# Band attention: value products moved two head pairs behind the scores, with an issue order on the tensor engine

A Trainium2 kernel in Tile, reviewed for correctness before it was run.

## The reference

~~~python
import jax, jax.numpy as jnp
from jax import lax
import numpy as np
D_MODEL = 2048
BATCH = 1
SEQ = 256
DEPTH = 1
CHUNK = 64
HG_HEADS = 8
HG_DK = 128
HG_DV = 128
HG_WIDTH = HG_HEADS * HG_DV
AT_HEADS = 16
AT_DH = 64
AT_WIDTH = AT_HEADS * AT_DH
LEFT_CHUNKS = 8
BAND = (LEFT_CHUNKS + 1) * CHUNK
REL_CLIP = 256
N_REL = 2 * REL_CLIP + 1
D_FF = 4 * D_MODEL
N_BRANCH = 2
EPS = 1e-6
D_IN = 4 * HG_WIDTH + 3 * AT_WIDTH + N_BRANCH * D_MODEL
SPLIT_POINTS = (HG_WIDTH, 2 * HG_WIDTH, 3 * HG_WIDTH, 4 * HG_WIDTH,
                4 * HG_WIDTH + AT_WIDTH, 4 * HG_WIDTH + 2 * AT_WIDTH, 4 * HG_WIDTH + 3 * AT_WIDTH)
kernel_name = "hybrid_hgrn2_chunkattn_gated_block"
def rms_norm(x, w):
    xf = x.astype(jnp.float32)
    y = xf * lax.rsqrt(jnp.mean(xf * xf, axis=-1, keepdims=True) + EPS)
    return (y * w.astype(jnp.float32)).astype(x.dtype)
def hgrn2_scan(q, k, v, log_g):
    B, H, T, DK = q.shape
    DV = v.shape[-1]
    nc = T // CHUNK
    def to_chunks(a):
        return a.reshape(B, H, nc, CHUNK, a.shape[-1]).transpose(2, 0, 1, 3, 4)
    causal = jnp.tril(jnp.ones((CHUNK, CHUNK), dtype=bool))
    def step(S, inp):
        qc, kc, vc, gc = inp
        b = jnp.cumsum(gc, axis=2)
        o_inter = jnp.einsum('bhtk,bhkv->bhtv', qc * jnp.exp(b), S)
        diff = b[:, :, :, None, :] - b[:, :, None, :, :]
        decay = jnp.exp(jnp.where(causal[:, :, None], diff, -jnp.inf))
        scores = jnp.einsum('bhtk,bhtsk,bhsk->bhts', qc, decay, kc)
        o_intra = jnp.einsum('bhts,bhsv->bhtv', scores, vc)
        b_last = b[:, :, -1:, :]
        S_new = jnp.exp(b_last[:, :, 0, :])[..., None] * S + jnp.einsum(
            'bhsk,bhsv->bhkv', kc * jnp.exp(b_last - b), vc)
        return S_new, o_inter + o_intra
    S0 = jnp.zeros((B, H, DK, DV), jnp.float32)
    _, o = lax.scan(step, S0, (to_chunks(q), to_chunks(k), to_chunks(v), to_chunks(log_g)))
    return o.transpose(1, 2, 0, 3, 4).reshape(B, H, T, DV)
def chunk_band_attention(q, k, v, rel_bias):
    B, H, T, Dh = q.shape
    nc = T // CHUNK
    pad = LEFT_CHUNKS * CHUNK
    kp = jnp.pad(k, ((0, 0), (0, 0), (pad, 0), (0, 0)))
    vp = jnp.pad(v, ((0, 0), (0, 0), (pad, 0), (0, 0)))
    idx = (jnp.arange(nc) * CHUNK)[:, None] + jnp.arange(BAND)[None, :]
    kb = kp[:, :, idx, :]
    vb = vp[:, :, idx, :]
    qc = q.reshape(B, H, nc, CHUNK, Dh)
    valid = idx >= pad
    t = jnp.arange(CHUNK)
    j = jnp.arange(BAND)
    rel = t[:, None] + pad - j[None, :]
    rel_idx = jnp.clip(rel, -REL_CLIP, REL_CLIP) + REL_CLIP
    bias = rel_bias[:, rel_idx].astype(jnp.float32)
    s = jnp.einsum('bhnqd,bhnkd->bhnqk', qc, kb).astype(jnp.float32) * (Dh ** -0.5) + bias[:, None]
    s = jnp.where(valid[:, None, :], s, -jnp.inf)
    p = jax.nn.softmax(s, axis=-1).astype(v.dtype)
    o = jnp.einsum('bhnqk,bhnkd->bhnqd', p, vb)
    return o.reshape(B, H, T, Dh)
def mixer_block(u, w_in, lb, hg_norm_w, rel_bias, w_branch_a, w_branch_b, w_out):
    B, T, _ = u.shape
    z = u @ w_in
    hq, hf, hi, hg, aq, ak, av, gates = jnp.split(z, SPLIT_POINTS, axis=-1)
    def to_heads(a, h):
        return a.reshape(B, T, h, -1).transpose(0, 2, 1, 3)
    f = jax.nn.sigmoid(hf.astype(jnp.float32))
    g = lb + (1.0 - lb) * f
    log_g = jnp.log(g)
    kk = 1.0 - g
    q = jax.nn.silu(hq.astype(jnp.float32)) * (HG_DK ** -0.5)
    o = hgrn2_scan(to_heads(q, HG_HEADS), to_heads(kk, HG_HEADS),
                   to_heads(hi.astype(jnp.float32), HG_HEADS), to_heads(log_g, HG_HEADS))
    o = o.transpose(0, 2, 1, 3)
    o = rms_norm(o, hg_norm_w) * jax.nn.silu(hg.reshape(B, T, HG_HEADS, HG_DV).astype(jnp.float32))
    y_a = o.reshape(B, T, HG_WIDTH).astype(u.dtype)
    ya = chunk_band_attention(to_heads(aq, AT_HEADS), to_heads(ak, AT_HEADS),
                              to_heads(av, AT_HEADS), rel_bias)
    y_b = ya.transpose(0, 2, 1, 3).reshape(B, T, AT_WIDTH)
    gate_a, gate_b = jnp.split(jax.nn.sigmoid(gates), 2, axis=-1)
    merged = gate_a * (y_a @ w_branch_a) + gate_b * (y_b @ w_branch_b)
    return merged @ w_out
def setup_inputs(seed: int = 0) -> dict:
    key = jax.random.key(seed)
    ks = jax.random.split(key, 13)
    f32 = jnp.float32
    x = jax.random.normal(ks[0], (BATCH, SEQ, D_MODEL), f32)
    w_in = jax.random.normal(ks[1], (DEPTH, D_MODEL, D_IN), f32) * D_MODEL ** -0.5
    lb_logits = jax.random.normal(ks[2], (DEPTH + 1, HG_WIDTH), f32)
    hg_norm_w = 1.0 + 0.02 * jax.random.normal(ks[3], (DEPTH, HG_DV), f32)
    rel_bias = 0.1 * jax.random.normal(ks[4], (DEPTH, AT_HEADS, N_REL), f32)
    w_branch_a = jax.random.normal(ks[5], (DEPTH, HG_WIDTH, D_MODEL), f32) * HG_WIDTH ** -0.5
    w_branch_b = jax.random.normal(ks[6], (DEPTH, AT_WIDTH, D_MODEL), f32) * AT_WIDTH ** -0.5
    w_out = jax.random.normal(ks[7], (DEPTH, D_MODEL, D_MODEL), f32) * D_MODEL ** -0.5
    norm_mix_w = 1.0 + 0.02 * jax.random.normal(ks[8], (DEPTH, D_MODEL), f32)
    norm_mlp_w = 1.0 + 0.02 * jax.random.normal(ks[9], (DEPTH, D_MODEL), f32)
    w_up = jax.random.normal(ks[10], (DEPTH, D_MODEL, D_FF), f32) * D_MODEL ** -0.5
    w_down = jax.random.normal(ks[11], (DEPTH, D_FF, D_MODEL), f32) * D_FF ** -0.5
    norm_final_w = 1.0 + 0.02 * jax.random.normal(ks[12], (D_MODEL,), f32)
    return {"x": x, "w_in": w_in, "lb_logits": lb_logits, "hg_norm_w": hg_norm_w,
            "rel_bias": rel_bias, "w_branch_a": w_branch_a, "w_branch_b": w_branch_b,
            "w_out": w_out, "norm_mix_w": norm_mix_w, "norm_mlp_w": norm_mlp_w,
            "w_up": w_up, "w_down": w_down, "norm_final_w": norm_final_w}
def reference(x, w_in, lb_logits, hg_norm_w, rel_bias, w_branch_a, w_branch_b, w_out,
              norm_mix_w, norm_mlp_w, w_up, w_down, norm_final_w):
    lb_all = jnp.cumsum(jax.nn.softmax(lb_logits.astype(jnp.float32), axis=0), axis=0)
    h = x
    for l in range(DEPTH):
        h = h + mixer_block(rms_norm(h, norm_mix_w[l]), w_in[l], lb_all[l], hg_norm_w[l],
                            rel_bias[l], w_branch_a[l], w_branch_b[l], w_out[l])
        u = rms_norm(h, norm_mlp_w[l])
        h = h + jnp.square(jax.nn.relu(u @ w_up[l])) @ w_down[l]
    return rms_norm(h, norm_final_w)
_drawn_inputs = setup_inputs
def setup_inputs(seed=0):
    import zlib
    import numpy as np
    out = dict(_drawn_inputs(seed))
    spreads = {}
    factors = {'hg_norm_w': 21.624,
     'rel_bias': 44.645,
     'norm_mix_w': 5.431,
     'norm_mlp_w': 14.59,
     'norm_final_w': 24.835}
    for name, (base, spread) in spreads.items():
        noise = np.random.default_rng([zlib.crc32(name.encode()), seed]).standard_normal(out[name].shape)
        drawn = base * np.exp(spread * noise) if base else spread * noise
        out[name] = __import__('jax').numpy.asarray(drawn.astype(out[name].dtype))
    for name, factor in factors.items():
        out[name] = (out[name] * factor).astype(out[name].dtype)
    return out
~~~

## The kernel before

This version passed the check below.

Parts that the change does not touch are left out, as marked.

~~~python
from contextlib import ExitStack
import concourse.bass as bass
import concourse.tile as tile
from concourse import mybir
from concourse._compat import with_exitstack
from concourse.masks import make_identity
F32 = mybir.dt.float32
F32R = mybir.dt.float32r
I32 = mybir.dt.int32
AF = mybir.ActivationFunctionType
ALU = mybir.AluOpType
AX = mybir.AxisListType
PSUM = bass.MemoryType.PSUM
P = 128
T = 256
NM = T // P
D = 2048
KD = D // P
FF = 8192
NC = 512
CH = 64
EPS = 1e-6
HG = 1024
DK = 128
NH = 4
NEG = -1e30
LN_MIN = 2.0 ** -64
C_HQ, C_HF, C_AQ, C_AK, C_GA, C_GB = 0, HG, 2 * HG, 3 * HG, 4 * HG, 4 * HG + D
C_HI, C_HG, C_AV = 0, HG, 2 * HG
# ... lines 30 to 42 left out
):
# ... lines 44 to 46 left out
    const = ctx.enter_context(tc.tile_pool(name="const", bufs=1))
    apool = ctx.enter_context(tc.tile_pool(name="apool", bufs=8))
    small = ctx.enter_context(tc.tile_pool(name="small", bufs=4))
    wpool = ctx.enter_context(tc.tile_pool(name="wpool", bufs=1))
    ps_cms = [tc.tile_pool(name=n, bufs=2, space=PSUM) for n in ("ps_acc", "ps_tp", "ps_sm")]
    ps_acc, ps_tp, ps_sm = [cm.__enter__() for cm in ps_cms]
    vt = const.tile([P, 48], F32, name="vt")
    nc.scalar.dma_start(vt, cols)
    wmix, wmlp = vt[:, 0:16], vt[:, 16:32]
    ident = const.tile([P, P], F32, name="ident")
    make_identity(nc, ident)
    ones = const.tile([P, 1], F32, name="ones")
    nc.gpsimd.memset(ones, 1.0)
    warm = const.tile([P, P], F32, name="warm")
    ps_warm = ps_sm.tile([P, P], F32, name="ps_warm", tag="sm")
# ... lines 62 to 65 left out
    mhalf = const.tile([P, 32], F32, name="mhalf")
    nc.gpsimd.memset(mhalf[:, 0:4], -0.5)
    room = small.tile([P, 88], F32, name="room", tag="room", bufs=1)
    nc.gpsimd.memset(room, 0.0)
    casts, marks = [], []
    def split(hi, lo, src, copy=None):
        casts[:] = [(copy or nc.scalar.copy)(hi, src)]
        return nc.vector.tensor_tensor(lo, src, hi.bitcast(F32), op=ALU.subtract)
    def rsqrt(dst, ssq, n, width):
        ms = small.tile([P, width], F32, name="ms", tag=f"ms{width}")
        nc.vector.tensor_scalar(ms, ssq, 1.0 / n, EPS, op0=ALU.mult, op1=ALU.add)
        nc.gpsimd.tensor_tensor(dst, ms, mhalf[:, :width], op=ALU.pow)
    def new_act(what):
        return apool.tile([P, 4, 2, T], F32R, name=f"act_{what}", tag="act")
    def transpose4(src, what):
        tp = turns_in.tile([P, 4, P], F32, name=f"tp_{what}", tag="tp")
# ... lines 82 to 84 left out
    def weights(w, n0, nkt, ncols, what, pieces=None, kt0=0, beside=0):
# ... lines 86 to 88 left out
        for k0 in range(0, nkt, half):
            raw, wh, wl = (wpool.tile([P, 2 * NC], d, name=f"{t}_{what}_{k0}", tag=t, bufs=n).rearrange("p (a n) -> p a n", n=ncols)
# ... lines 91 to 93 left out
            while a < half:
# ... lines 95 to 97 left out
                with tc.high_priority(offset=2000):
                    split(wh[:, a:a + n], wl[:, a:a + n], raw[:, a:a + n], nc.vector.tensor_copy if n == 1 and not beside else None)
                for j in range(a, a + n):
                    yield k0 + j, wh[:, j, :], wl[:, j, :]
                a += n
    def new_acc(what):
        return ps_acc.tile([P, 2, NC], F32, name=f"acc_{what}", tag="acc")
    def mm3(acc, hi, lo, wh, wl, first, last):
        nc.tensor.matmul(acc, hi, wh, start=first, stop=False, skip_group_check=True)
        nc.tensor.matmul(acc, hi, wl, start=False, stop=False, skip_group_check=True)
        nc.tensor.matmul(acc, lo, wh, start=False, stop=last, skip_group_check=True)
    def lhs_of(lhs, kt, m):
        return [lhs[kt // 4][:, kt % 4, u, m * P:(m + 1) * P] for u in range(2)]
# ... lines 111 to 131 left out
    def mm_t(acc, rhs, nkt, kt, wh, wl):
        r = rhs[kt // 4][:, kt % 4]
        last = kt == nkt - 1
        def high():
            for cb in range(2):
                nc.tensor.matmul(acc[:, cb, :], wh[:, cb * P:(cb + 1) * P], r.rearrange("p u t -> p (u t)"),
                                 start=kt == 0, stop=last)
        def low():
            for cb in range(2):
                nc.tensor.matmul(acc[:, cb, 0:T], wl[:, cb * P:(cb + 1) * P], r[:, 0, :], start=False, stop=False)
        for f in (low, high) if last else (high, low):
            f()
    def add_parts(dst, acc):
        with tc.high_priority(offset=2000):
            nc.scalar.copy(dst, acc[:, :, T:])
            nc.vector.tensor_tensor(dst, acc[:, :, 0:T], dst, op=ALU.add)
    hpool_cm = tc.tile_pool(name="hpool", bufs=1, reuse_waits="tile")
    hp = hpool_cm.__enter__()
    def h2(what, bufs=10):
        return hp.tile([P, 2, T], F32, name=what, tag="h2", bufs=bufs)
# ... lines 152 to 157 left out
    xsq = small.tile([P, NM], F32, name="xsq", tag="xsq", bufs=1)
    def squares(m):
        xr = apool.tile([P, D], F32, name=f"xr{m}", tag="act")
# ... lines 161 to 163 left out
    for kt, n in zip(starts, steps):
        c, a = kt // 4, kt % 4
        xw = h2(f"xw{kt}")[:, :n]
        nc.sync.dma_start(xw, x_t[:, kt:kt + n, :])
        with tc.high_priority(offset=2000):
            for j in range(n):
                g, hi = wmix[:, kt + j:kt + j + 1], xT[c][:, a + j, 0, :]
                if kt < 2:
                    nc.vector.tensor_scalar(hi, xw[:, j, :], g, None, op0=ALU.mult)
                else:
                    nc.scalar.activation(hi, xw[:, j, :], AF.Copy, scale=g)
# ... lines 175 to 180 left out
    def rows(factors, what):
        wide = hp.tile([P, NM, P], F32, name=f"wide_{what}", tag="wide", bufs=1)
        nc.vector.tensor_copy(wide, bc(factors, 2, P))
        tp = ps_tp.tile([P, NM, P], F32, name=f"tp_{what}", tag="tp")
        for m in range(NM):
            nc.tensor.transpose(tp[:, m, :], wide[:, m, :], ident)
        r = const.tile([P, T], F32, name=f"rows_{what}")
        nc.vector.tensor_copy(r, tp.rearrange("p m t -> p (m t)"))
        return r
    l0, l1 = vt[:, 32:40], vt[:, 40:48]
    lb = const.tile([P, 8], F32, name="lb")
    omlb = const.tile([P, 8], F32, name="omlb")
    lm = const.tile([P, 8], F32, name="lm")
    e01 = const.tile([P, 2, 8], F32, name="e01")
# ... lines 195 to 208 left out
    LEVELS = (2, 8, 32)
    mask1 = hp.tile([P, 64], F32, name="mask1")
    band(mask1, [[-2, 64]], 1)
    masks = hp.tile([P, len(LEVELS), 192], F32, name="masks")
# ... lines 213 to 216 left out
    reset = hp.tile([P, 2 * T], F32, name="reset")
    nc.gpsimd.memset(reset, 1.0)
    nc.gpsimd.memset(reset.rearrange("p (c t) -> p c t", t=CH)[:, :, 0:1], 0.0)
    hgw = hp.tile([P, DK], F32, name="hgw")
    nc.gpsimd.dma_start(hgw, bass.AP(tensor=hg_norm_w.tensor, offset=hg_norm_w.offset, ap=[[0, P], [1, DK]]))
    c128 = const.tile([P, 2, 4], F32, name="c128")
    nc.gpsimd.memset(c128, 1.0)
# ... lines 224 to 229 left out
    rstd = const.tile([P, NM], F32, name="rstd")
    rsqrt(rstd, xsq, D, NM)
    rstd_t = rows(rstd, "rstd")
    rstd8_t = const.tile([P, T], F32, name="rstd8_t")
    nc.vector.tensor_scalar(rstd8_t, rstd_t, 0.125, None, op0=ALU.mult)
    f1, z1 = h2("f1"), h2("zq1")
    add_parts(f1, acc_f1)
    add_parts(z1, gemm_t(xT, w_in_t, C_HQ + T, KD, "hq1"))
    def z_t(col, what, dst, factor, acc=None):
        add_parts(dst, acc or gemm_t(xT, w_in_t, col, KD, what))
        nc.vector.tensor_tensor(dst, dst, bc(factor, 1, 2), op=ALU.mult)
        return dst
    def hf_pair(u, f):
# ... lines 243 to 249 left out
        nc.vector.tensor_scalar(kk, f, -1.0, 1.0, op0=ALU.mult, op1=ALU.add)
        nc.vector.tensor_scalar(f, f, LN_MIN, None, op0=ALU.max)
        lg = h2(f"lg{u}")
        nc.scalar.activation(lg, f, AF.Ln)
# ... lines 254 to 257 left out
    def hq_pair(u, z, g):
# ... lines 259 to 261 left out
        q = hp.tile([P, 2, NM, 192], F32, name=f"q{u}", tag="q", bufs=2)
# ... lines 263 to 268 left out
    def v_chunk(g):
        acc = gemm(xT, w_in_n, C_HI + g * NC, KD, f"hi{g}")
        vs = []
        for m in range(NM):
            v = hp.tile([P, NC], F32, name=f"v{g}{m}", tag="tok", bufs=7)
            nc.scalar.activation(v, acc[:, m, :], AF.Copy, scale=rstd[:, m:m + 1])
            vs.append(v)
        return vs
    def hg_chunk(g):
        acc = gemm(xT, w_in_n, C_HG + g * NC, KD, f"hg{g}")
        gws = []
        for m in range(NM):
            s = hp.tile([P, NC], F32, name=f"gw{g}{m}", tag="tok", bufs=7)
# ... lines 282 to 284 left out
            nc.vector.tensor_tensor(s3, s3, bc(hgw, 1, NH), op=ALU.mult)
            gws.append(s)
        return gws
    def hgrn_scores(n, made):
        kk, b, q = made["kk"], made["b"], made["q"]
        sd = hp.tile([P, 2, NM, P], F32, name=f"sd{n}", tag="sd", bufs=2)
        so = hp.tile([P, 2, P], F32, name=f"so{n}", tag="so", bufs=2)
        held = {}
        def diagonal():
            for h in range(2):
                ps = ps_sm.tile([P, NM, 192], F32, name=f"ps{n}_1{h}", tag="sm")
                for m in range(NM):
                    nc.tensor.matmul(ps[:, m, :], kk[:, h, m * P:(m + 1) * P], q[:, h, m, :], start=True, stop=True)
                nc.vector.tensor_tensor(sd[:, h], ps[:, :, 0:P], bc(ident, 1, NM), op=ALU.mult)
                nc.vector.copy_predicated(sd[:, h].rearrange("p m (j u) -> p m j u", u=2)[:, :, :, 1],
                                          bc(mask1.bitcast(I32), 1, NM), ps[:, :, P:])
        def factors(i, B):
# ... lines 302 to 305 left out
            el = hp.tile([P, npar, 4, B], F32, name=f"el{n}_{B}", tag="e", bufs=2)
            nc.vector.tensor_tensor(el, bc(end, 3, B), bv, op=ALU.subtract)
            nc.scalar.activation(el, el, AF.Exp)
            er = hp.tile([P, npar, 4, B], F32, name=f"er{n}_{B}", tag="e", bufs=2)
            rr = hp.tile([P, npar, 4], F32, name=f"rr{n}_{B}", tag=f"rr{B}", bufs=2)
# ... lines 311 to 321 left out
            kl = hp.tile([P, npar, 4, B], F32, name=f"kl{n}_{B}", tag="kl", bufs=3)
            nc.vector.tensor_tensor(kl, blocks(kk), el, op=ALU.mult)
            qr = hp.tile([P, npar, 6, B], F32, name=f"qr{n}_{B}", tag="qr", bufs=2)
# ... lines 325 to 330 left out
        def level(i, B):
# ... lines 332 to 334 left out
            for h in range(2):
                ps = ps_sm.tile([P, NM, 192], F32, name=f"ps{n}_{B}{h}", tag="sm")
                for m in range(NM):
                    a = 2 * h + m
                    nc.tensor.matmul(ps[:, m, :], klf[:, a * P:(a + 1) * P], qrf[:, a * 192:(a + 1) * 192],
                                     start=True, stop=True)
                dst = sd[:, h].rearrange("p m (n w) -> p m n w", w=4 * B)
                src = ps.rearrange("p m (n w) -> p m n w", w=6 * B)
# ... lines 343 to 346 left out
        def factors128():
# ... lines 348 to 351 left out
            d128 = small.tile([P, 2, 4], F32, name=f"d128{n}", tag="d128", bufs=2)
# ... lines 353 to 358 left out
            kc = hp.tile([P, 2, 4, 32], F32, name=f"kc{n}", tag="kc", bufs=1)
            nc.vector.tensor_tensor(kc, heads(kl)[:, :, 0], bc(c128, 3, 32), op=ALU.mult)
            ql = hp.tile([P, 2, 4, 32], F32, name=f"ql{n}", tag="ql", bufs=1)
# ... lines 362 to 364 left out
        def level128():
            kc, ql = held["128"]
            ps = ps_sm.tile([P, 2, P], F32, name=f"ps{n}_128", tag="sm")
            for h in range(2):
                nc.tensor.matmul(ps[:, h, :], kc[:, h].rearrange("p v b -> p (v b)"),
                                 ql[:, h].rearrange("p v b -> p (v b)"), start=True, stop=True)
            nc.scalar.copy(so, ps)
        f = [lambda i=i, B=B: factors(i, B) for i, B in enumerate(LEVELS)]
# ... lines 373 to 378 left out
    def hgrn_out(g, h0, sc, vs, gws):
        sd, so = sc
        n = f"{g}{h0}"
        hi, lo = ya[g][:, :, 0, :], ya[g][:, :, 1, :]
        os = []
        def outputs(m):
            po = ps_sm.tile([P, 2, DK], F32, name=f"po{n}{m}", tag="sm")
            for h in range(2):
                c = slice((h0 + h) * DK, (h0 + h + 1) * DK)
                if m:
                    nc.tensor.matmul(po[:, h, :], so[:, h, :], vs[0][:, c], start=True, stop=False)
                nc.tensor.matmul(po[:, h, :], sd[:, h, m, :], vs[m][:, c], start=m == 0, stop=True)
            o = hp.tile([P, 2, DK], F32, name=f"o{n}{m}", tag="o", bufs=4)
            sq = hp.tile([P, 2, DK], F32, name=f"osq{n}{m}", tag="osq", bufs=1)
            s2 = small.tile([P, 2], F32, name=f"os{n}{m}", tag="os")
            nc.scalar.activation(sq, po, AF.Square)
            nc.vector.tensor_reduce(s2, sq, axis=AX.X, op=ALU.add)
            ro = small.tile([P, 2], F32, name=f"ro{n}{m}", tag="ro")
            rsqrt(ro, s2, DK, 2)
            for h in range(2):
                c = slice((h0 + h) * DK, (h0 + h + 1) * DK)
                nc.vector.scalar_tensor_tensor(o[:, h, :], po[:, h, :], ro[:, h:h + 1], gws[m][:, c],
                                               op0=ALU.mult, op1=ALU.mult)
            os.append(o)
        def finish(m):
            tp = ps_tp.tile([P, 2, P], F32, name=f"tpo{n}{m}", tag="tp")
            for h in range(2):
                nc.tensor.transpose(tp[:, h, :], os[m][:, h, :], ident)
            with tc.high_priority(offset=2000):
                split(hi[:, h0:h0 + 2, m * P:(m + 1) * P], lo[:, h0:h0 + 2, m * P:(m + 1) * P], tp)
        return [lambda m=m: outputs(m) for m in range(NM)], [lambda m=m: finish(m) for m in range(NM)]
    def fq(u):
# ... lines 411 to 423 left out
        return made, decay, query
    def scores(n, made, gap, first=None, between=()):
        sc = []
        steps = []
        def one(i):
            if not i:
                out, fs = hgrn_scores(n, made)
                sc.extend(out)
                steps.extend(fs)
            steps[i]()
        todo = [(gap if i or first is None else first, lambda i=i: one(i)) for i in range(8)]
        for at, f in between:
            todo.insert(at, (gap, f))
        later(*todo)
        return sc
    def group(g, s0, s1, vs, gws, gap, gap2):
        parts = {}
        def outputs(h0, sc, m):
            if not m:
                parts[h0] = hgrn_out(g, h0, sc, vs, gws)
            parts[h0][0][m]()
        later(*[(gap, lambda h0=h0, sc=sc, m=m: outputs(h0, sc, m)) for h0, sc in ((0, s0), (2, s1)) for m in range(NM)])
        return [(gap2, lambda h0=h0, m=m: parts[h0][1][m]()) for h0 in (0, 2) for m in range(NM)]
    ya += [new_act(f"ya{g}") for g in range(2)]
    a0, a1 = fq(0), fq(1)
    a0[1]()
    a0[2]()
    s0 = scores(0, a0[0], 5, 13, ((5, a1[1]), (8, a1[2])))
    vs0 = v_chunk(0)
    s1 = scores(1, a1[0], 4)
    gws0 = hg_chunk(0)
    turns0 = group(0, s0, s1, vs0, gws0, 4, 3)
    a2 = fq(2)
    later((3, a2[1]), (3, a2[2]), *turns0)
    s2 = scores(2, a2[0], 4)
    a3 = fq(3)
    later((3, a3[1]), (3, a3[2]))
    vs1 = v_chunk(1)
    s3 = scores(3, a3[0], 4)
    gws1 = hg_chunk(1)
    later(*group(1, s2, s3, vs1, gws1, 2, 2))
    acc_q = [gemm_t(xT, w_in_t, C_AQ + i * T, KD, f"aq0{i}") for i in range(2)]
    while behind:
        tick(9)
    hpool_cm.__exit__(None, None, None)
    tk = ctx.enter_context(tc.tile_pool(name="tokens", bufs=1, reuse_waits="tile"))
    xp = ctx.enter_context(tc.tile_pool(name="xpool", bufs=1, reuse_waits="tile"))
    bpool_cm = tc.tile_pool(name="bpool", bufs=1, reuse_waits="tile")
    bp = bpool_cm.__enter__()
    ps_cms.pop().__exit__(None, None, None)
    ps_cms.append(tc.tile_pool(name="ps_sc", bufs=1, space=PSUM, reuse_waits="tile"))
    ps_sc = ps_cms[-1].__enter__()
    yb = []
    TOK = 11
    def qk_chunk(col, what, factor, acc=None):
        return z_t(col, what, bp.tile([P, 2, T], F32, name=f"{what}T", tag="qk", bufs=6), factor, acc)
    def attn_pair(g, pr, qT, kT):
        sc = ps_sc.tile([P, 2, NC], F32, name=f"s{g}{pr}", tag="sc")
        with tc.high_priority(offset=2000):
            for d, q, k in ((slice(0, P), slice(0, P), slice(0, P)), (slice(P, 3 * P), slice(P, T), slice(0, T))):
                for j in range(2):
                    r = slice(64 * j, 64 * j + 64)
                    nc.tensor.matmul(sc[:, j, d], qT[r, q], kT[r, k], start=True, stop=True)
        return [attn_head(g * 8 + 2 * pr + j, sc[:, j, 0:3 * P]) for j in range(2)]
    def attn_head(hd, ps):
        bias = bp.tile([P, T], F32, name=f"bias{hd}", tag="bias", bufs=3)
        rb = rel_bias[hd]
        nc.gpsimd.dma_start(bias, bass.AP(tensor=rb.tensor, offset=rb.offset + P + 1, ap=[[1, P], [1, T]]))
        nc.gpsimd.memset(bias[0:CH, 0:CH], NEG)
        s = bp.tile([P, 3 * P], F32, name=f"sb{hd}", tag="s", bufs=2)
        nc.vector.tensor_tensor(s[:, 0:P], ps[:, 0:P], rev(bias[:, 0:P]), op=ALU.add)
        nc.vector.tensor_tensor(s[:, P:], ps[:, P:], rev(bias), op=ALU.add)
        mx = small.tile([P, 2], F32, name=f"mx{hd}", tag="mx")
        nc.vector.tensor_reduce(mx[:, 0:1], s[:, 0:P], axis=AX.X, op=ALU.max, negate=True)
        nc.vector.tensor_reduce(mx[:, 1:2], s[:, P:], axis=AX.X, op=ALU.max, negate=True)
        sums = small.tile([P, 2], F32, name=f"sum{hd}", tag="sums")
        nc.scalar.activation(s[:, 0:P], s[:, 0:P], AF.Exp, bias=mx[:, 0:1], accum_out=sums[:, 0:1])
        nc.scalar.activation(s[:, P:], s[:, P:], AF.Exp, bias=mx[:, 1:2], accum_out=sums[:, 1:2])
        rs = small.tile([P, 2], F32, name=f"rs{hd}", tag="rs")
        nc.vector.reciprocal(rs, sums)
        nc.vector.tensor_scalar(s[:, 0:P], s[:, 0:P], rs[:, 0:1], None, op0=ALU.mult)
        nc.vector.tensor_scalar(s[:, P:], s[:, P:], rs[:, 1:2], None, op0=ALU.mult)
        tp = ps_tp.tile([P, 3, P], F32, name=f"tpp{hd}", tag="tp")
        for i in range(3):
            nc.tensor.transpose(tp[:, i, :], s[:, i * P:(i + 1) * P], ident)
        pt = bp.tile([P, 3, P], F32, name=f"pt{hd}", tag="pt", bufs=4)
        nc.scalar.copy(pt, tp)
        return pt
    def attn_values(g, pr, pts, vs):
        hi, lo = yb[g][:, :, 0, :], yb[g][:, :, 1, :]
        po = ps_tp.tile([P, T], F32, name=f"pa{g}{pr}", tag="tp")
        with tc.high_priority(offset=2000):
            for i, src, dst in ((0, slice(0, 2), slice(0, T)), (1, slice(2, 3), slice(P, T))):
                for j, pt in ((1, pts[1]), (0, pts[0])):
                    r = slice(64 * j, 64 * j + 64)
                    nc.tensor.matmul(po[r, dst], vs[i][:, P * pr + 64 * j:P * pr + 64 * j + 64], pt[:, src, :].rearrange("p a t -> p (a t)"),
                                     start=i == 0, stop=i == 1, skip_group_check=True)
        split(hi[:, pr, :], lo[:, pr, :], po)
    def token(what, pool=None):
        if pool is not None:
            return pool.tile([P, NC], F32, name=what, tag="t2", bufs=8)
        return tk.tile([P, NC], F32, name=what, tag="t", bufs=TOK)
    def sigmoid(gate, acc, m):
        with tc.high_priority(offset=2000):
            nc.scalar.activation(gate, acc, AF.Sigmoid, scale=rstd[:, m:m + 1])
        return gate
    def fours(t):
        return t.rearrange("p (k t) -> p k t", t=P)
    def combos(lhs, what, home, made, blocks=None):
        a = {}
        def block(m, j):
            if blocks:
                a[m, j] = blocks[m, j]
                return
            a[m, j] = fours(token(f"a{m}{j}_{what}"))
            x = lhs[j][:, :, :, m * P:(m + 1) * P].bitcast(F32)
            nc.vector.tensor_tensor(a[m, j], x[:, :, 0, :], x[:, :, 1, :], op=ALU.add)
        def final(i, s):
            t = home.tile([P, 4, 2, P], F32R, name=f"S{i}_{what}", tag=f"S{i}", bufs=1)
            split(t[:, :, 0, :], t[:, :, 1, :], s)
            made[i] = [[t[:, k, u, :] for u in range(2)] for k in range(4)]
        def one():
            for m in range(NM):
                for j in range(2):
                    block(m, j)
# ... lines 549 to 558 left out
    def buf(tag, what):
        if "fifth" in homes:
            taken[tag] += 1
        last = taken[tag] > 0 and taken[tag] % 5 == 0
        return (homes["fifth"] if last else wpool).tile([P, 2 * NC], F32R, name=f"{tag}_{what}", tag=tag, bufs=1 if last else 4)
    def piece(w, what, n0, k0, tag="raw"):
        pool, bufs = {"raw": (wpool, 6), "rawd": (xp, 2), "rawp": (xp, 3)}[tag]
        raw = pool.tile([P, 2 * NC], F32, name=f"{tag}_{what}", tag=tag, bufs=bufs)
# ... lines 567 to 572 left out
    def parts(raw, what):
# ... lines 574 to 576 left out
        if turned:
            dst = [t.rearrange("p (a c n) -> p a c n", a=2, n=T) for t in made]
            src = raw.rearrange("p (c a n) -> p a c n", a=2, n=T)
        with tc.high_priority(offset=2000):
            lows.append(split(dst[0], dst[1], src))
        return [t.rearrange("p (a n) -> p a n", a=2) for t in made]
    pairs = {}
    def bank(what):
        if "banks" in homes:
            return homes["banks"].tile([P, NC], F32, name=f"acc_{what}", tag="k")
# ... lines 587 to 590 left out
    def evict(dst, acc):
        with tc.high_priority(offset=2000):
            nc.vector.tensor_tensor(dst, acc, dst, op=ALU.add)
    LATE = [(12, 13), (14, 15)]
    ITEMS = [(1, (8, 9)), (1, (10, 11)), (0, (8, 9)), (0, (10, 11)), (0, (12, 13)), (0, (14, 15))] + [(1, ks) for ks in LATE]
    class Unit:
# ... lines 597 to 612 left out
        def copy(self, dst, i):
            with tc.high_priority(offset=2000):
                nc.scalar.copy(dst, self.c[i])
            return dst
# ... lines 617 to 625 left out
        def begun(self, i, j):
            self.bank(i)
            if self.fresh:
                x = self.lhs()[0]
                nc.tensor.matmul(self.c[i], x[:, 0, 0, 0:P], x[:, 0].rearrange("p u t -> p (u t)"), start=True, stop=False,
                                 skip_group_check=True)
            self.copy(self.c[i], j)
        def less(self, i, t):
            with tc.high_priority(offset=2000):
                nc.vector.tensor_tensor(self.c[i], self.c[i], t, op=ALU.subtract)
        def sums(self, dst, src):
            with tc.high_priority(offset=2000):
                for a, b in zip(self.raw[dst], self.raw[src]):
                    nc.vector.tensor_tensor(a[0], a[0], b[0], op=ALU.add)
        def sent(self, dst, src):
            with tc.high_priority(offset=2000):
                for a, b in zip(self.raw[dst], self.raw[src]):
                    nc.gpsimd.dma_start(a[0], b[0], accum_op=ALU.add)
        def plain(self, n, ks, which=range(NM)):
            while self.steps and self.steps[0][0] <= ks[-1] // 4:
                self.steps.pop(0)[1]()
            if (n, ks) not in self.raw:
                self.load_item()
            with ExitStack() as es:
                if marks and not n and ks in LATE:
                    es.enter_context(tc.issue_after(marks[0].ins))
                wh, wl = parts(self.raw[n, ks], f"{self.what}r{n}_{ks[0]}")
            def half(m, c=slice(0, NC)):
# ... lines 654 to 665 left out
    def flush():
        while late:
            late.pop(0)()
    def run(u, then=None):
        def q():
            if late:
# ... lines 672 to 683 left out
        u.bank("11")
        u.product("11", "A", u.block(0, 0), True)
        u.begun("21", "11")
        q()
# ... lines 688 to 690 left out
        u.bank("22")
        u.product("22", "A", u.comb(5), True)
        u.begun("12", "22")
        q()
# ... lines 695 to 699 left out
        u.product("11", "D", u.block(0, 1))
        with ExitStack() as es:
            if u.fresh:
                es.enter_context(tc.issue_after(lows[-1].ins))
            u.sums("A", "C")
        u.sent("D", "A")
# ... lines 706 to 711 left out
        if then:
            with ExitStack() as es:
                if u.held:
                    es.enter_context(tc.issue_after(u.dma[0, (10, 11)].ins))
                then.load("A")
        u.step(next(at))
# ... lines 718 to 739 left out
            for m, n, c in ((0, 0, slice(0, NC)), (0, 1, slice(0, NC)), (1, 1, slice(0, T)), (1, 0, slice(0, NC)), (1, 1, slice(T, NC))):
                for h in ends[n]:
                    h(m, c)
                u.done(m, n, u.c["12"[m] + "12"[n]], c)
            return
        u.step(next(at))
        u.plain(0, (12, 13))
        item(u)
        u.step(next(at))
        u.plain(0, (14, 15))
        marks.clear()
        item(then)
        u.end(0)
        while u.steps:
            u.step(99)
        def rest():
            u.plain(1, LATE[1])
            u.end(1)
        late.append(lambda: u.plain(1, LATE[0]))
        late.append(rest)
    Sx = {}
    for f in combos(xT, "x", tk, Sx):
        f()
    av = [[None] * NM for _ in range(2)]
    def values(m, n, acc):
        av[n][m] = token(f"av{n}{m}")
        nc.scalar.activation(av[n][m], acc, AF.Copy, scale=rstd[:, m:m + 1])
    def alone(u, then=None):
        run(u, then)
        flush()
        pairs.clear()
    qT = [qk_chunk(C_AQ + i * T, f"aq{i}", rstd8_t, acc_q[i]) for i in range(2)]
    kT = [qk_chunk(C_AK + i * T, f"ak{i}", rstd_t) for i in range(2)]
    pts = None
    for i in range(4):
        if i > 1:
            qT.append(qk_chunk(C_AQ + i * T, f"aq{i}", rstd8_t))
            kT.append(qk_chunk(C_AK + i * T, f"ak{i}", rstd_t))
        if not i:
            alone(Unit(lambda: xT, lambda: Sx, w_in_n, C_AV, "av", values))
        if not i % 2:
            yb.append(new_act(f"yb{i // 2}"))
        for pr in (2 * i, 2 * i + 1):
            last, pts = pts, attn_pair(pr // 4, pr % 4, qT[i][:, pr % 2, :], kT[i][:, pr % 2, :])
            if last:
                attn_values((pr - 1) // 4, (pr - 1) % 4, last, av[(pr - 1) // 4])
    attn_values(1, 3, pts, av[1])
    ga, gb = [], []
    units = []
    for gates, c, col, what, fresh in ((ga, 0, C_GA, "ga", False), (ga, 2, C_GA, "ga", True), (gb, 0, C_GB, "gb", True), (gb, 2, C_GB, "gb", False)):
        def done(m, n, acc, gates=gates, c=c, what=what):
            while len(gates) <= c + n:
                gates.append([None] * NM)
            gates[c + n][m] = sigmoid(token(f"gate_{what}{c + n}{m}", tkb if (what == "ga") == (c == 2) else None), acc, m)
        units.append(Unit(lambda: xT, lambda: Sx, w_in_t, col + c * NC, f"{what}{c}", done, fresh=fresh, held=what == "ga" and c > 0))
    alone(*units[:2])
    del units[0]
    bpool_cm.__exit__(None, None, None)
    for cm in ps_cms[::-1]:
        cm.__exit__(None, None, None)
    homes["fifth"] = ctx.enter_context(tc.tile_pool(name="fifths", bufs=1, reuse_waits="tile"))
    tkb_cm = tc.tile_pool(name="gates", bufs=1, reuse_waits="tile")
    tkb = tkb_cm.__enter__()
    homes["banks"] = ctx.enter_context(tc.tile_pool(name="ps_k", bufs=6, space=PSUM, reuse_waits="tile"))
    ps_tp2 = ctx.enter_context(tc.tile_pool(name="ps_tp2", bufs=2, space=PSUM, reuse_waits="tile"))
    turns_in = ps_tp2
    def gemm2(lhs, w, n0, nkt, what):
        acc = [bank(f"{what}{m}") for m in range(NM)]
        for k in range(0, nkt, 2):
            wh, wl = parts(piece(w, f"{what}{k}", n0, k), f"{what}{k}")
            for m in range(NM):
                for a in range(2):
                    mm3(acc[m], *lhs_of(lhs, k + a, m), wh[:, a], wl[:, a], k + a == 0, k + a == nkt - 1)
        return acc
    for u, then in zip(units, units[1:] + [None]):
        run(u, then)
    flush()
    mT, Sm, m_sums = [], {}, []
    def turned(lhs, n, name, src):
        def one(m):
            if not m:
                lhs.append(new_act(name))
            hi, lo = lhs[n][:, :, 0, :], lhs[n][:, :, 1, :]
            split(hi[:, :, m * P:(m + 1) * P], lo[:, :, m * P:(m + 1) * P], transpose4(src[n][m], f"{name}{m}"))
# ... lines 824 to 840 left out
    m3 = ga[3]
    tkb_cm.__exit__(None, None, None)
    sp = ctx.enter_context(tc.tile_pool(name="spool", bufs=1, reuse_waits="tile"))
    dp = ctx.enter_context(tc.tile_pool(name="hstore", bufs=1, space=bass.MemoryType.DRAM))
    hd = [[dp.tile([P, NC], F32, name=f"hd{n}{m}", tag=f"hd{n}{m}") for m in range(NM)] for n in range(4)]
    h1 = [[None] * NM for _ in range(4)]
    ssq2 = small.tile([P, NM, 4], F32, name="ssq2", tag="ssq2")
    hT = []
    Sh = {}
    hw = {}
    def h_blocks(n0):
        def one(n, m):
            if not m:
                hT.append(new_act(f"h{n}"))
            hi, lo = hT[n][:, :, 0, :], hT[n][:, :, 1, :]
            t = h1[n][m]
            tp = transpose4(t, f"h{n}{m}")
            tmp = fours(token(f"hw_{n}_{m}"))
            hw[m, n] = tmp
            with tc.high_priority(offset=2000):
                nc.vector.tensor_tensor(tmp, tp, bc(wmlp[:, 4 * n:4 * n + 4], 2, P), op=ALU.mult)
                split(hi[:, :, m * P:(m + 1) * P], lo[:, :, m * P:(m + 1) * P], tmp)
            nc.scalar.activation(tp.rearrange("p k t -> p (k t)"), t, AF.Square, accum_out=ssq2[:, m, n:n + 1])
        def factor():
            ssum2 = small.tile([P, NM], F32, name="ssum2", tag="ssum")
            nc.vector.tensor_reduce(ssum2, ssq2, axis=AX.X, op=ALU.add)
            rsqrt(rstd2, ssum2, D, NM)
        def soon(f):
            with tc.high_priority(offset=2000):
                f()
            if 4 not in Sh:
                marks.append(casts[0])
        return [(n if n0 else 99, lambda n=n, m=m: one(n, m)) for n in (n0, n0 + 1) for m in range(NM)] + [
            (99, lambda f=f: soon(f), 6) for f in ([factor] if n0 else combos(hT, "h", sp, Sh, hw))]
    rstd2 = const.tile([P, NM], F32, name="rstd2")
    def h_out(m, n, acc):
        t = token(f"h1_{n}_{m}")
        with tc.high_priority(offset=2000):
            nc.gpsimd.dma_start(t, x[m * P:(m + 1) * P, n * NC:(n + 1) * NC])
        evict(t, acc)
        nc.gpsimd.dma_start(hd[n][m], t)
        h1[n][m] = t
    ssq3 = small.tile([P, NM, 6], F32, name="ssq3", tag="ssq3", bufs=1)
    ssum3 = small.tile([P, NM], F32, name="ssum3", tag="ssum")
    rstd3 = const.tile([P, NM], F32, name="rstd3")
    NQ = 4
# ... lines 887 to 889 left out
    for qd in range(NQ):
        last = qd == NQ - 1
        uT, rs, Su, blocks = [], {}, {}, {}
        def turns(c0, uT=uT, rs=rs, Su=Su, blocks=blocks, qd=qd):
            def one(c, m):
                if not m:
                    uT.append(new_act(f"u{qd}{c}"))
                hi, lo = uT[c][:, :, 0, :], uT[c][:, :, 1, :]
                tp = transpose4(rs[c, m], f"u{qd}{c}{m}")
# ... lines 899 to 904 left out
        for c in range(0, 4, 2):
            def done(m, n, acc, c=c, rs=rs, qd=qd):
                t = token(f"r{qd}{c}{n}{m}")
                with tc.high_priority(offset=2000):
                    nc.scalar.activation(t, acc, AF.Relu, scale=rstd2[:, m:m + 1])
                nc.scalar.activation(t, t, AF.Square)
                rs[c + n, m] = t
            units.append(Unit(lambda: hT, lambda: Sh, w_up, qd * (FF // NQ) + c * NC, f"up{qd}{c}", done,
                              steps=(lambda turns=turns: turns(0)) if c else (lambda: ()) if qd else (lambda: h_blocks(2)), start=3 if c else 0, held=not qd and not c))
        def out_of(m, n, acc, c=slice(0, NC), last=last, qd=qd):
            if not last:
                t = token(f"y{qd}{n}{m}")
                with tc.high_priority(offset=2000):
                    nc.scalar.copy(t, acc)
                nc.gpsimd.dma_start(hd[n][m], t, accum_op=ALU.add)
# ... lines 920 to 925 left out
            if n == 2:
                with tc.high_priority(offset=3000):
                    nc.vector.tensor_reduce(ssum3[:, m:m + 1], ssq3[:, m, 0:4 + m], axis=AX.X, op=ALU.add)
            if n < 3:
                nc.vector.tensor_tensor(r, r, wf[:, n * NC:(n + 1) * NC], op=ALU.mult)
            elif c.stop == NC:
# ... lines 932 to 934 left out
                for i in (2, 0, 3, 1):
# ... lines 936 to 938 left out
                    elif i == 2:
                        nc.vector.tensor_scalar(t, t, f, None, op0=ALU.mult)
                    else:
                        nc.scalar.activation(t, t, AF.Copy, scale=f)
                    (nc.scalar if m and i == 1 else nc.sync).dma_start(out[m * P:(m + 1) * P, i * NC:(i + 1) * NC], t)
        def finals():
            nc.gpsimd.memset(ssq3[:, :, 0:1], D * EPS)
            fin["w"] = apool.tile([P, D], F32, name="wf", tag="act")
            nc.gpsimd.dma_start(fin["w"], bass.AP(tensor=norm_final_w.tensor, offset=norm_final_w.offset, ap=[[0, P], [1, D]]))
            nc.scalar.activation(fin["w"], fin["w"], AF.Copy, scale=D ** 0.5)
            for m in range(NM):
                fin[m] = apool.tile([P, D], F32, name=f"fin{m}", tag="act")
                for n in range(4):
                    nc.gpsimd.dma_start(fin[m][:, n * NC:(n + 1) * NC], hd[n][m])
        for n0 in (0, 2):
            units.append(Unit(lambda uT=uT: uT, lambda Su=Su: Su, w_down, n0 * NC, f"dn{qd}{n0}",
                              lambda m, n, acc, *c, n0=n0, out_of=out_of: out_of(m, n0 + n, acc, *c), kt0=qd * KD,
                              steps=(lambda: ()) if n0 else (lambda turns=turns, last=last: turns(2) + [(3, finals)] * last),
                              start=0, tail=last and n0 == 2))
    for u, then in zip(units, units[1:] + [None]):
        run(u, then)
_INS = ["x", "x_t", "cols", "w_in_t", "w_in_n", "hg_norm_w", "rel_bias", "w_branch_a", "w_branch_b", "w_out",
        "w_up", "w_down", "norm_final_w"]
_OUTS = [((1, 256, 2048), "float32")]
def kernel(**inputs):
    import numpy as _np
    import concourse.bacc as _bacc
    import concourse.tile as _tile
    from concourse import mybir as _mybir
    from concourse.bass_utils import run_bass_kernel_spmd as _run
    nc = _bacc.Bacc("TRN2", target_bir_lowering=False, num_devices=1)
    arrays, args = {}, []
# ... lines 971 to 982 left out
    for name in _INS:
        a = _np.ascontiguousarray(inputs[name])
        arrays[f"in_{name}_dram"] = a
        args.append(nc.dram_tensor(f"in_{name}_dram", a.shape, _mybir.dt.from_np(a.dtype), kind="ExternalInput").ap())
    for i, (shape, dtype) in enumerate(_OUTS):
        dt = _mybir.dt.from_np(_np.dtype(dtype))
        args.append(nc.dram_tensor(f"out_{i}_dram", shape, dt, kind="ExternalOutput").ap())
    with _tile.TileContext(nc) as tc:
        tile_hybrid_block(tc, *args)
    r = _run(nc, [arrays], core_ids=[0])
# ... lines 993 to 995 left out
~~~

## The change

The change gives the softmax chain of each head pair more time before its probabilities are needed. The value products now run two pairs behind the score products instead of one, and `issue_after` queues them behind the newest pair's score matmuls, so the tensor engine always starts the next softmax first. All pairs' probability tiles are kept in a list, and the last two pairs are finished after the loop. Each head's three transposes are also reordered to `(1, 2, 0)`.

~~~diff
--- before.py
+++ after.py
@@ -476,15 +476,16 @@
     yb = []
     TOK = 11
     def qk_chunk(col, what, factor, acc=None):
         return z_t(col, what, bp.tile([P, 2, T], F32, name=f"{what}T", tag="qk", bufs=6), factor, acc)
+    scored = []
     def attn_pair(g, pr, qT, kT):
         sc = ps_sc.tile([P, 2, NC], F32, name=f"s{g}{pr}", tag="sc")
         with tc.high_priority(offset=2000):
             for d, q, k in ((slice(0, P), slice(0, P), slice(0, P)), (slice(P, 3 * P), slice(P, T), slice(0, T))):
                 for j in range(2):
                     r = slice(64 * j, 64 * j + 64)
-                    nc.tensor.matmul(sc[:, j, d], qT[r, q], kT[r, k], start=True, stop=True)
+                    scored[:] = [nc.tensor.matmul(sc[:, j, d], qT[r, q], kT[r, k], start=True, stop=True)]
         return [attn_head(g * 8 + 2 * pr + j, sc[:, j, 0:3 * P]) for j in range(2)]
     def attn_head(hd, ps):
         bias = bp.tile([P, T], F32, name=f"bias{hd}", tag="bias", bufs=3)
         rb = rel_bias[hd]
@@ -503,17 +504,19 @@
         nc.vector.reciprocal(rs, sums)
         nc.vector.tensor_scalar(s[:, 0:P], s[:, 0:P], rs[:, 0:1], None, op0=ALU.mult)
         nc.vector.tensor_scalar(s[:, P:], s[:, P:], rs[:, 1:2], None, op0=ALU.mult)
         tp = ps_tp.tile([P, 3, P], F32, name=f"tpp{hd}", tag="tp")
-        for i in range(3):
+        for i in (1, 2, 0):
             nc.tensor.transpose(tp[:, i, :], s[:, i * P:(i + 1) * P], ident)
         pt = bp.tile([P, 3, P], F32, name=f"pt{hd}", tag="pt", bufs=4)
         nc.scalar.copy(pt, tp)
         return pt
     def attn_values(g, pr, pts, vs):
         hi, lo = yb[g][:, :, 0, :], yb[g][:, :, 1, :]
         po = ps_tp.tile([P, T], F32, name=f"pa{g}{pr}", tag="tp")
-        with tc.high_priority(offset=2000):
+        with ExitStack() as es:
+            es.enter_context(tc.high_priority(offset=2000))
+            es.enter_context(tc.issue_after(scored[0].ins))
             for i, src, dst in ((0, slice(0, 2), slice(0, T)), (1, slice(2, 3), slice(P, T))):
                 for j, pt in ((1, pts[1]), (0, pts[0])):
                     r = slice(64 * j, 64 * j + 64)
                     nc.tensor.matmul(po[r, dst], vs[i][:, P * pr + 64 * j:P * pr + 64 * j + 64], pt[:, src, :].rearrange("p a t -> p (a t)"),
@@ -769,9 +772,9 @@
         flush()
         pairs.clear()
     qT = [qk_chunk(C_AQ + i * T, f"aq{i}", rstd8_t, acc_q[i]) for i in range(2)]
     kT = [qk_chunk(C_AK + i * T, f"ak{i}", rstd_t) for i in range(2)]
-    pts = None
+    pts = []
     for i in range(4):
         if i > 1:
             qT.append(qk_chunk(C_AQ + i * T, f"aq{i}", rstd8_t))
             kT.append(qk_chunk(C_AK + i * T, f"ak{i}", rstd_t))
@@ -779,12 +782,13 @@
             alone(Unit(lambda: xT, lambda: Sx, w_in_n, C_AV, "av", values))
         if not i % 2:
             yb.append(new_act(f"yb{i // 2}"))
         for pr in (2 * i, 2 * i + 1):
-            last, pts = pts, attn_pair(pr // 4, pr % 4, qT[i][:, pr % 2, :], kT[i][:, pr % 2, :])
-            if last:
-                attn_values((pr - 1) // 4, (pr - 1) % 4, last, av[(pr - 1) // 4])
-    attn_values(1, 3, pts, av[1])
+            pts.append(attn_pair(pr // 4, pr % 4, qT[i][:, pr % 2, :], kT[i][:, pr % 2, :]))
+            if pr > 1:
+                attn_values((pr - 2) // 4, (pr - 2) % 4, pts[pr - 2], av[(pr - 2) // 4])
+    for pr in (6, 7):
+        attn_values(1, pr - 4, pts[pr], av[1])
     ga, gb = [], []
     units = []
     for gates, c, col, what, fresh in ((ga, 0, C_GA, "ga", False), (ga, 2, C_GA, "ga", True), (gb, 0, C_GB, "gb", True), (gb, 2, C_GB, "gb", False)):
         def done(m, n, acc, gates=gates, c=c, what=what):
~~~

## The check

The check is the build for the chip, then a run in the instruction-level simulator with its race detector on. The run must end, and the outputs must be finite and agree with the reference within bounds. The ways it can end:

A. it passes
B. a data race: two accesses to the same memory (SBUF, PSUM or DRAM) that nothing orders, a PSUM bank conflict among them
C. a semaphore race: a wait that different increments can meet, or an increment or clear that is not ordered with a wait and can change what the wait sees
D. deadlock or hang: instructions wait on each other for ever, whether the build finds the cycle, the simulator stops, or the run times out
E. NaN or inf turns up in an output or on the way
F. wrong values: finite, but they differ from the reference by more than the check allows
G. a read of memory that was never written or still holds another tile's data, or an access out of bounds
H. the build refuses the kernel: no space, an operand or instruction that the hardware rules do not allow, or a check of the builder such as low-precision accumulation
I. the chip stops the program with an error

## The review, before the run

**Indices.** In the loop, pr = 2..7 finishes pairs 0..5. The tail `for pr in (6, 7)` finishes (1,2) and (1,3). Every pair is done once. `yb[1]` is appended at i = 2, before its first use at pr = 6. `av[(pr - 2) // 4]` matches the pair's group. Safe.

**`scored`.** It is rebound at each matmul, so it holds the last score matmul of the newest pair. That matmul precedes the value products in code order, and both sit on the tensor engine. The edge points backward and makes no cycle by itself. `.ins` is used the same way on other results, as in `lows[-1].ins`.

**Transposes.** Order `(1, 2, 0)` writes three disjoint column ranges of `tp`, and `nc.scalar.copy(pt, tp)` reads all of them afterwards. Safe.

**PSUM flags in `po`.** `start=i == 0` covers columns 0:T, then i = 1 adds on P:T. The two heads use partitions 0–63 and 64–127, which are separate quadrants. This is unchanged.

**`sc`, one slot.** Pair 2's scores wait for pair 1's bias adds. Those need `s` slots (bufs=2), freed by pair 0's transposes. This chain completes.

**`qk`, 6 slots.** These tiles are read only by the score matmuls, so the extra lag does not lengthen their life.

**`pt`, 4 slots: the doubtful place.** The line is still `tag="pt", bufs=4`, and each pair writes two tiles. With a lag of one, the live tiles are two pairs, exactly 4. With a lag of two, the code writes pair pr's tiles before it reads pair pr-2's, so it wants 6. At pr = 2:

- pt0..pt3 hold all four slots.
- pt4 and pt5 need pt0 or pt1 back, which only `attn_values(0, 0, ...)` frees. That call comes after `attn_pair` for pair 2.

Reordering could rescue this if pair 0's value products could run before `nc.scalar.copy(pt, tp)` for head 4. They write `po`, which is `ps_tp.tile(..., tag="tp")`, the same tag as each head's transpose tile. `ps_tp` has bufs=2. Code order of first writes in that tag is now:

tpp0, tpp1, tpp2, tpp3, tpp4, tpp5, pa00, …

First writes within a tag keep that order, so pa00 comes after tpp4 and tpp5, which occupy both slots. The cycle closes:

1. pa00 needs tpp4 or tpp5 released.
2. tpp4 is released by the copy into pt4, and tpp5 by the copy into pt5.
3. pt4 needs a slot held by pt0..pt3.
4. pt0 and pt1 are released by pair 0's value matmuls, which write pa00. pt2 and pt3 wait for pair 1's value matmuls, whose `po` (pa01) is later still in the same tag.

`high_priority(offset=2000)` cannot break this, because priority does not reorder first writes within a tag. `issue_after` only pushes the value matmuls later.

No other slot is hidden. `ps_acc` takes 2 × 2 banks, `ps_tp` 2 and `ps_sc` 2. That is all eight 2 KiB banks that the Trainium skill's PSUM page gives per partition.

In the old order pa00 came before tpp4 and needed only the copy into pt2, which had a free slot. That explains why the earlier version passed. Six `pt` slots would remove the cycle: pt4 and pt5 could then be written, and tpp4 and tpp5 drained, before pa00.

**Races and numerics.** Semaphores are generated from the tile accesses, and no arithmetic changes. Nothing new there.

Least trust: `pt` at bufs=4 together with the shared two-slot `tp` tag, at pr = 2. The scheduler should find no instruction able to proceed while building.

A 7%, B 1%, C 1%, D 87%, E 0.5%, F 1%, G 1%, H 1%, I 0.5%.

Forecast: D

## The result

The version deadlocked.

~~~text
DeadlockException: Deadlock detected!
Tile pt4_3132 (needed by I-3133, InstTensorCopy from kernel.py::511) is waiting for a slot of tag 'pt' of pool 'bpool' (bufs=4); all of that tag's slots are held by pt0_3034, pt1_3056, pt2_3083, pt3_3105.
Tile pa00_3156 (needed by I-3157, InstMatmult from kernel.py::522) is waiting for a slot of tag 'tp' of pool 'ps_tp' (bufs=2); all of that tag's slots are held by tpp4_3128, tpp5_3150.
Tile bias11_3489 (needed by I-3490, InstDMACopy from kernel.py::492) is waiting for a slot of tag 'bias' of pool 'bpool' (bufs=3); all of that tag's slots are held by bias10_3467, bias8_3411, bias9_3433.
Tile s11_3462 (needed by I-3463, InstMatmult from kernel.py::487) is waiting for a slot of tag 'sc' of pool 'ps_sc' (bufs=1); all of that tag's slots are held by s10_3406.
Tile sb8_3414 (needed by I-3415, InstTensorTensor from kernel.py::495) is waiting for a slot of tag 's' of pool 'bpool' (bufs=2); all of that tag's slots are held by sb6_3171, sb7_3193.
Tile rawd_gb0D0_4442 (needed by I-4443, InstDMACopy from kernel.py::573) is waiting for a slot of tag 'rawd' of pool 'xpool' (bufs=2); all of that tag's slots are held by rawd_ga2D0_4096, rawd_ga2D2_4098.
Tile rawp_ga2r0_10_4222 (needed by I-4223, InstDMACopy from kernel.py::573) is waiting for a slot of tag 'rawp' of pool 'xpool' (bufs=3); all of that tag's slots are held by rawp_ga2r0_8_4192, rawp_ga2r1_10_4190, rawp_ga2r1_8_4132.
Tile wh_ga2p12C2_4260 (needed by I-4262, InstTensorCopy from kernel.py::72) is waiting for a slot of tag 'wh' of pool 'wpool' (bufs=4); all of that tag's slots are held by wh_ga2p11A0_4195, wh_ga2p11A2_4205, wh_ga2p22A0_4225, wh_ga2p22A2_4235.
If the tiles on a line above must be live at the same time, raise bufs= for their tag or give some of them another tag.
  line 994, in kernel: with _tile.TileContext(nc) as tc:
~~~

## The repair

A later version passed the same check. Against the failing version:

~~~diff
--- before.py
+++ after.py
@@ -472,25 +472,27 @@
     bp = bpool_cm.__enter__()
     ps_cms.pop().__exit__(None, None, None)
     ps_cms.append(tc.tile_pool(name="ps_sc", bufs=1, space=PSUM, reuse_waits="tile"))
     ps_sc = ps_cms[-1].__enter__()
     yb = []
     TOK = 11
     def qk_chunk(col, what, factor, acc=None):
         return z_t(col, what, bp.tile([P, 2, T], F32, name=f"{what}T", tag="qk", bufs=6), factor, acc)
     scored = []
-    def attn_pair(g, pr, qT, kT):
+    def attn_pair(g, pr, qT, kT, ready):
         sc = ps_sc.tile([P, 2, NC], F32, name=f"s{g}{pr}", tag="sc")
         with tc.high_priority(offset=2000):
             for d, q, k in ((slice(0, P), slice(0, P), slice(0, P)), (slice(P, 3 * P), slice(P, T), slice(0, T))):
                 for j in range(2):
                     r = slice(64 * j, 64 * j + 64)
                     scored[:] = [nc.tensor.matmul(sc[:, j, d], qT[r, q], kT[r, k], start=True, stop=True)]
+        if ready:
+            attn_values(*ready)
         return [attn_head(g * 8 + 2 * pr + j, sc[:, j, 0:3 * P]) for j in range(2)]
     def attn_head(hd, ps):
         bias = bp.tile([P, T], F32, name=f"bias{hd}", tag="bias", bufs=3)
         rb = rel_bias[hd]
         nc.gpsimd.dma_start(bias, bass.AP(tensor=rb.tensor, offset=rb.offset + P + 1, ap=[[1, P], [1, T]]))
         nc.gpsimd.memset(bias[0:CH, 0:CH], NEG)
         s = bp.tile([P, 3 * P], F32, name=f"sb{hd}", tag="s", bufs=2)
         nc.vector.tensor_tensor(s[:, 0:P], ps[:, 0:P], rev(bias[:, 0:P]), op=ALU.add)
         nc.vector.tensor_tensor(s[:, P:], ps[:, P:], rev(bias), op=ALU.add)
@@ -777,21 +779,20 @@
     for i in range(4):
         if i > 1:
             qT.append(qk_chunk(C_AQ + i * T, f"aq{i}", rstd8_t))
             kT.append(qk_chunk(C_AK + i * T, f"ak{i}", rstd_t))
         if not i:
             alone(Unit(lambda: xT, lambda: Sx, w_in_n, C_AV, "av", values))
         if not i % 2:
             yb.append(new_act(f"yb{i // 2}"))
         for pr in (2 * i, 2 * i + 1):
-            pts.append(attn_pair(pr // 4, pr % 4, qT[i][:, pr % 2, :], kT[i][:, pr % 2, :]))
-            if pr > 1:
-                attn_values((pr - 2) // 4, (pr - 2) % 4, pts[pr - 2], av[(pr - 2) // 4])
+            ready = ((pr - 2) // 4, (pr - 2) % 4, pts[pr - 2], av[(pr - 2) // 4]) if pr > 1 else None
+            pts.append(attn_pair(pr // 4, pr % 4, qT[i][:, pr % 2, :], kT[i][:, pr % 2, :], ready))
     for pr in (6, 7):
         attn_values(1, pr - 4, pts[pr], av[1])
     ga, gb = [], []
     units = []
     for gates, c, col, what, fresh in ((ga, 0, C_GA, "ga", False), (ga, 2, C_GA, "ga", True), (gb, 0, C_GB, "gb", True), (gb, 2, C_GB, "gb", False)):
         def done(m, n, acc, gates=gates, c=c, what=what):
             while len(gates) <= c + n:
                 gates.append([None] * NM)
             gates[c + n][m] = sigmoid(token(f"gate_{what}{c + n}{m}", tkb if (what == "ga") == (c == 2) else None), acc, m)
~~~

## Which parts matter

Each of these was run through the same check:

- the repair without its part at lines 488 to 488 (from `return [attn_head(g * 8 + 2 * pr + j, sc[:, j, 0:3 * P]) for j in rang`) of the failing version: was refused by the build ("  line 993, in kernel: with _tile.TileContext(nc) as tc:")

## Why

**The fault.** It is the place of the `attn_values` call relative to two slot counts that the change left alone: `tag="pt", bufs=4`, and the tag `tp` of `ps_tp` with two slots. Transpose tiles (`tpp`) and value products (`po`, named `pa`) share the tag `tp`.

The loop now makes all of pair pr's probability tiles before it finishes pair pr-2. Each pair has two heads, so pairs 0 and 1 own pt0 to pt3 and pair 2 owns pt4 and pt5. At pr = 2 the code order is:

1. tpp4, then the copy into pt4
2. tpp5, then the copy into pt5
3. pa00, whose matmuls read pt0 and pt1

The message gives the same order: tpp4_3128, pt4_3132, tpp5_3150, pa00_3156.

**The cycle.** pt4 is written at I-3133 by the copy. It waits for a slot held by pt0 to pt3, all earlier in code. pt0 and pt1 are freed by pair 0's value matmuls, which begin at I-3157, after the waiter. pt2 and pt3 are freed only by pair 1's, later still.

pa00 is written at I-3157. It waits for a slot held by tpp4 and tpp5, both earlier. Each is freed only by its own copy, into pt4 or pt5. So pt4 waits for pa00 and pa00 waits for pt4 or pt5. Tiles of one tag are first written in code order, and tpp4 and tpp5 are already written, so priority cannot help.

**The other lines of the message.** sb6 and sb7 belong to pair 3. Their transposes need `tp` slots after pa00, so sb8 waits. s10 (pair 4) then keeps the only `sc` slot, so s11 (pair 5) waits, and bias8 to bias10 stay unread. The `rawd`, `rawp` and `wh` lines belong to the gate products traced afterwards. The message names the tiles that hold their slots, but not what keeps those tiles from being freed. The repair changes none of their slot counts and passes, so they are not a separate fault.

**What is not the cause.** Since s10 was placed, pair 2's scores had long been issued, so the `issue_after` edge was already met. The list `scored`, the transpose order `(1, 2, 0)`, the list `pts` and the tail loop all stay in the passing version.

**The repair.** `attn_pair` takes `ready` and calls `attn_values(*ready)` after the score matmuls and before the two `attn_head` calls. The order in `tp` becomes tpp2, tpp3, pa00, tpp4, tpp5. pa00 needs tpp2 or tpp3 freed, and the copies into pt2 and pt3 have slots. The value matmuls then free pt0 and pt1 for pt4 and pt5. Four slots suffice, and the tail needs exactly pt12 to pt15. The scores of pair pr still precede the value products of pair pr-2. This cures the cycle rather than hiding it.

The signature, the `ready` tuple and the removed call in the loop are the rest of the same move. Without the inserted call the build refused the kernel. That run has no value products for pairs 0 to 5 at all, so it shows the call is needed but does not compare two positions for it. Its full error is not printed.

**Not settled.** Raising `pt` to 6, not run, should also break the cycle. By the same count 5 may do, since a slot for pt4 alone frees tpp4 for pa00. Whether SBUF has room for the extra 1536 bytes per partition per tile is not shown. A separate PSUM tag for `po` has no bank left: 4 + 2 + 2 are in use.

## On a chip

The build stops with the deadlock, so no program reaches a chip and nothing can go wrong there; this rests on the tool message, which is raised on leaving the `TileContext`. The page "Debugging Trainium Hangs" of the Trainium skill lists waits that cannot be satisfied as a cause of hangs, so the same order with the same buffers and hand-written waits should hang; not run.

## The review in hindsight

The review was right in both cause and letter. The deciding step was to list the first writes of the shared PSUM tag in code order, "tpp0, tpp1, tpp2, tpp3, tpp4, tpp5, pa00, …", after counting that `pt` was full. A full `pt` alone would not have been enough, because pair 0's value products might have been scheduled earlier. The shared tag `tp` is what forbids that, and the review checked it before concluding. The message names the same two waits: pt4 behind pt0 to pt3, and pa00 behind tpp4 and tpp5.

It also explained why the older order passed. Its "it wants 6" is the right count for the code order; by its own chain, a fifth slot should already let tpp4 drain and pa00 proceed, so 5 may be enough to break the cycle (neither was run). It proposed more slots and did not see that moving the call ahead of the heads keeps four.

## What to carry to other kernels

When a consumer is moved one trip later, recount the live tiles of every tag it frees, at the point in code where the next producer runs. If producer and consumer also write tiles of one shared tag, list that tag's first writes in order, because a later consumer cannot pass an earlier producer, whatever its priority. Placing the consumer between the early matmuls and the slot-taking part of the next trip can keep the lag without more buffers, as the passing version does.
